# A change to a kernel

A Trainium2 kernel in raw Bass. Each change is traced through the code before it is run; then its result is given, and at the end why.

## The inputs

From the reference program:

~~~python
D_MODEL = 1024
BATCH = 1
SEQ = 512
DEPTH = 1
CHUNK = 64
Q_BLOCK = 128
ROPE_THETA = 10000.0
NORM_EPS = 1e-6
DA_HEADS = 4
DA_QK_DIM = 64
DA_V_DIM = 2 * DA_QK_DIM
DA_WIDTH = DA_HEADS * DA_V_DIM
HG_HEADS = 4
HG_DIM = 128
HG_WIDTH = HG_HEADS * HG_DIM
RW_HEADS = 8
RW_DIM = 64
RW_WIDTH = RW_HEADS * RW_DIM
RW_DECAY_LORA = 64
RW_A_LORA = 64
RW_V_LORA = 32
RW_GATE_LORA = 128
RW_GN_EPS = 64e-5
RW_COLS = (RW_WIDTH, RW_WIDTH, RW_WIDTH, RW_DECAY_LORA, RW_A_LORA, RW_GATE_LORA)
RW_SHIFT_WIDTH = sum(RW_COLS)
RW_SPLIT_IDX = tuple(np.cumsum(RW_COLS)[:-1].tolist())
N_BRANCHES = 3
FFN_HIDDEN = -(-8 * D_MODEL // (3 * 256)) * 256
ADA_WIDTH = 6 * D_MODEL
COL_SIZES = (
    2 * DA_HEADS * DA_QK_DIM, 2 * DA_HEADS * DA_QK_DIM, DA_WIDTH,
    HG_WIDTH, HG_WIDTH, HG_WIDTH, HG_WIDTH,
    RW_SHIFT_WIDTH,
    N_BRANCHES * D_MODEL,
)
IN_COLS = sum(COL_SIZES)
SPLIT_IDX = tuple(np.cumsum(COL_SIZES)[:-1].tolist())
~~~

The reference program's inputs, by name, type and shape:

~~~text
x: float32 [1, 512, 1024]
c: float32 [1, 1024]
positions: int32 [1, 512]
ada_w: float32 [1, 1024, 6144]
ada_b: float32 [1, 6144]
norm_mix_w: float32 [1, 1024]
norm_ffn_w: float32 [1, 1024]
w_in: float32 [1, 1024, 8448]
da_lambda: float32 [1, 4, 64]
da_subln_w: float32 [1, 128]
hg_lb: float32 [1, 512]
hg_norm_w: float32 [1, 128]
rw_mu: float32 [1, 1792]
rw_w0: float32 [1, 512]
rw_w2: float32 [1, 64, 512]
rw_a0: float32 [1, 512]
rw_a2: float32 [1, 64, 512]
rw_g2: float32 [1, 128, 512]
rw_k_k: float32 [1, 512]
rw_k_a: float32 [1, 512]
rw_r_k: float32 [1, 8, 64]
rw_gn_w: float32 [1, 512]
rw_gn_b: float32 [1, 512]
rw_v0: float32 [0, 512]
rw_v1: float32 [0, 512, 32]
rw_v2: float32 [0, 32, 512]
w_branch_a: float32 [1, 512, 1024]
w_branch_b: float32 [1, 512, 1024]
w_branch_c: float32 [1, 512, 1024]
w_out: float32 [1, 1024, 1024]
ffn_w_in: float32 [1, 1024, 5632]
ffn_w_out: float32 [1, 2816, 1024]
final_norm_w: float32 [1024]
~~~

## The kernel

This version passes the check below. Parts that the changes do not touch are left out, as marked.

~~~python
from contextlib import ExitStack
import concourse.bass as bass
from concourse import mybir
F32 = mybir.dt.float32
F32R = mybir.dt.float32r
U8 = mybir.dt.uint8
BF16 = mybir.dt.bfloat16
I32 = mybir.dt.int32
ALU = mybir.AluOpType
ACT = mybir.ActivationFunctionType
AX_X = mybir.AxisListType.X
P = 128
D = 1024
T = 512
KC = D // P
# ... lines 16 to 32 left out
C_ID, C_ONES, C_FREQ, C_EPS, C_GEPS, C_HPI, N_FIRST = 0, 128, 256, 257, 258, 259, 260
# ... lines 34 to 36 left out
EARLY = [
# ... lines 38 to 41 left out
    + [(("rw fin", k), n) for k, n in enumerate((1, 1, 4, 2, 2))]
# ... lines 43 to 59 left out
def stretch(place):
    total = 0
    for number, places in enumerate(EARLY):
        end = total + sum(n for _, n in places)
        for name, n in places:
            if name == place:
                return number, total, end
            total += n
    raise KeyError(place)
# ... lines 69 to 80 left out
def panel_stream(w_in, ada_w, wbr, w_out, f_in, f_out):
# ... lines 82 to 87 left out
    rw = [("w", stationary(w_in, RW_U + 256 * n)) for n in range(7)]
# ... lines 89 to 95 left out
    at_hg, at_da = (panels_before(stretch(place)[1]) for place in ("rw end", "hg end"))
# ... lines 97 to 113 left out
def panel_slots():
# ... lines 115 to 120 left out
    for m, slot in enumerate(slots):
# ... lines 122 to 137 left out
def bank_plan():
# ... lines 139 to 158 left out
    stretch_end = [0] + [stretch(place)[1] for place in ("rw end", "hg end", "da end")]
# ... lines 160 to 179 left out
    b.add("rw bonus")
    b.rotate(4)
    def inverse_start(n):
        for ab in range(2):
# ... lines 184 to 196 left out
        for ab in range(1 if n == PAIRS - 1 else 2):
# ... lines 198 to 206 left out
        last = c == PAIRS - 1
# ... lines 208 to 290 left out
        for which in range(2):
# ... lines 292 to 301 left out
def panel_ends():
    ends = [("bank", ("rw", 2 * n + 1)) for n in range(7)]
    early = [("bank", ("early", 2 * q + 1)) for q in range(N_EARLY // 2)]
    at_hg, at_da = (panels_before(stretch(place)[1]) for place in ("rw end", "hg end"))
# ... lines 306 to 314 left out
def build(nc, x, ada_w, w_in, wba, wbb, wbc, w_out, f_in, f_out, w2, a2, g2,
# ... lines 316 to 318 left out
    with ExitStack() as ctx:
# ... lines 320 to 332 left out
        masks = sb("masks", [P, 64 * LEVELS + 32 * BLOCK_MASKS], U8)
# ... lines 334 to 365 left out
        R = at("R", 16, [P, 4, T])
        K = at("K", 24, [P, 4, T])
        V = at("V", 32, [P, 4, T])
        A = at("A", 40, [P, 4, T])
        B = at("B", 48, [P, 4, T])
# ... lines 371 to 381 left out
        shifted = at("shifted", 80, [P, 32, 65])
        cum = at("cum", 88.125, [P, 4, T])
# ... lines 384 to 386 left out
        AR = at("AR", 0, [P, 4, 8, 2, 64])
        BK = at("BK", 72, [P, 4, 8, 2, 64])
# ... lines 389 to 392 left out
        UV = [at(f"UV{p}", 24 + 4 * p, [P, 2, 4, 2, 64]) for p in range(2)]
# ... lines 394 to 430 left out
        sg += [nc.alloc_sbuf_tensor_at(f"sg{2 + n}", [P, 3, 2, T], F32, offset=place)[:, :, :, :] for n, place in enumerate(h_place)]
        br = [at("br0", 12, [P, 2, T])[:, :, :], at("br1", 72, [P, 2, T])[:, :, :]]
        br += [nc.alloc_sbuf_tensor_at(f"br{2 + n}", [P, 2, T], F32, offset=place + 12 * 1024)[:, :, :]
               for n, place in enumerate(h_place)]
# ... lines 435 to 453 left out
        def sem(name):
            return ctx.enter_context(nc.semaphore(name))
# ... lines 456 to 474 left out
        s_dve_step = sem("dve_step")
# ... lines 476 to 484 left out
        s_hg_e_last = sem("hg_e_last")
        s_hg_e_left = sem("hg_e_left")
        s_hg_e_rel = sem("hg_e_rel")
        s_hg_hi = sem("hg_hi")
        s_hg_key = sem("hg_key")
        s_hg_last = sem("hg_last")
        s_hg_near = sem("hg_near")
        s_hg_q_b = sem("hg_q_b")
        s_hg_state = sem("hg_state")
        s_hg_lev = sem("hg_lev")
        s_hg_ln = sem("hg_ln")
        s_hg_ls_less_z = sem("hg_ls_less_z")
        s_hg_out = sem("hg_out")
        s_first_hi = sem("first_hi")
        s_first_low = sem("first_low")
        s_hg_rel = sem("hg_rel")
        s_hg_rstd = sem("hg_rstd")
        s_hg_split = sem("hg_split")
        s_hg_sq = sem("hg_sq")
        s_lam_dot = sem("lam_dot")
        s_lam_exp = sem("lam_exp")
        s_lambda_in = sem("lambda_in")
        s_lora_in = sem("lora_in")
        s_masks = sem("masks")
        s_masks_in = sem("masks_in")
        s_max = sem("max")
        s_merged = sem("merged")
        s_mg_hi = sem("mg_hi")
        s_mg_sum = sem("mg_sum")
        s_normed = sem("normed")
        s_x_normed = sem("x_normed")
        s_panel_hi = sem("panel_hi")
        s_panel_taken = sem("panel_taken")
        s_panel_used = sem("panel_used")
# ... lines 519 to 524 stand in the diff
        s_rw_hi = sem("rw_hi")
        s_rw_k_k = sem("rw_k_k")
        s_rw_kk2 = sem("rw_kk2")
        s_rw_lora = sem("rw_lora")
        s_rw_norm = sem("rw_norm")
        s_rw_norm_hi = sem("rw_norm_hi")
        s_rw_norm_lo = sem("rw_norm_lo")
        s_rw_bonus_hi = sem("rw_bonus_hi")
        s_rw_select = sem("rw_select")
        s_rw_prev = sem("rw_prev")
        s_rw_rkk = sem("rw_rkk")
        s_rw_rstd = sem("rw_rstd")
        s_rw_split = sem("rw_split")
        s_rw_sq = sem("rw_sq")
        s_rw_state = sem("rw_state")
        s_rw_sums = sem("rw_sums")
        s_rw_values = sem("rw_values")
        s_rw_zero = sem("rw_zero")
        s_rw_x = sem("rw_x")
        s_rw_xt = sem("rw_xt")
        s_rw_first = sem("rw_first")
        s_rw_blocks = sem("rw_blocks")
        s_stored = sem("stored")
        s_spilled = [sem("spilled0"), sem("spilled1")]
        s_z_in, s_hq_in, s_hg_in = sem("z_in"), sem("hq_in"), sem("hg_in")
        s_q_in, s_k_in = sem("q_in"), sem("k_in")
        s_hg_silu = sem("hg_silu")
        s_gates_in = [sem(f"gates_in{j}") for j in range(4)]
        s_branch_in = [sem(f"branch_in{j}") for j in range(4)]
        s_gated = sem("gated")
        s_u_prev_zero = sem("u_prev_zero")
        s_vectors_in = sem("vectors_in")
        s_x_again = sem("x_again")
        s_x_in = [sem(f"x_in{tb}") for tb in range(TB)]
# ... lines 559 to 562 left out
        def up(semaphore):
            counts[semaphore.name] = counts.get(semaphore.name, 0) + 1
            return counts[semaphore.name]
        def bank_of(*use):
            return psum[plan.of[use][0]]
        def full(*use):
            bank, k = plan.of[use]
            return bank_full[bank], k + 1
        def free_sem(*use):
            return bank_free[plan.of[use][0]]
# ... lines 573 to 575 left out
        weights = [n for n, (kind, _) in enumerate(panels) if kind == "w"]
        ends = panel_ends()
        assert len(ends) == len(weights)
        first_at = [i for i, (kind, _) in enumerate(panels) if kind == "first"]
        streamed = [i for i, (kind, _) in enumerate(panels) if kind != "first"]
# ... lines 581 to 599 left out
        def loaded(eng, n):
# ... lines 601 to 604 left out
            place, uses = raw_place(n)
            eng.wait_ge(raw_loaded[place], 16 * uses)
            a, cols = panels[n][1].shape[1:]
            return raw[:, place, 0:a * cols]
        def spilled(u):
            return s_spilled[u % 2], 16 * (u // 2 + 1)
        def split_by(place):
            number, part, end_ = stretch(place)
# ... lines 613 to 623 left out
        ident = cst[:, C_ID:C_ID + P]
# ... lines 625 to 634 left out
        HALF = (slice(0, 64), slice(64, 128))
        QUARTER = tuple(slice(32 * q, 32 * q + 32) for q in range(4))
        def chunks(tile):
            return tile[:, :, :].rearrange("p a (c t) -> p (a c) t", t=64)
        O = AR[:, :, :, :, :].rearrange("p a c w t -> p (a c) w t")[:, :, 0, :]
        def o_rows(hl):
            return O[:, 8 * hl:8 * hl + 8, :]
# ... lines 642 to 649 left out
        def _(sp):
# ... lines 651 to 654 left out
            for n, (kind, src) in enumerate(panels):
                if kind == "first":
                    f = first_at.index(n)
                    if f >= COND:
                        cond_released(sp, f - COND)
                    sp.dma_start(cond[f % COND][:, :, :], src).then_inc(s_cond_in[f], 16)
                    continue
                place = raw_place(n)[0]
                if taken_by(n) > RAW:
                    sp.wait_ge(s_panel_taken, taken_by(n) - RAW)
                if taken_by(n) - RAW == taken_by(weights[in_place]):
                    slot_released(sp, in_place)
                a, cols = src.shape[1:]
                dst = raw[:, place, 0:a * cols].rearrange("p (a n) -> p a n", a=a)
                sp.dma_start(dst, src).then_inc(raw_loaded[place], 16)
            for tb in range(TB):
                for n in range(2):
                    cols_ = slice(n * T, n * T + T)
                    sp.wait_ge(s_y_ready, 2 * tb + n + 1)
                    sp.dma_start(out[tb * P:tb * P + P, cols_], y[:, tb, cols_]).then_inc(s_stored, 16)
            sp.wait_ge(s_stored, 16 * 2 * TB)
        @block.gpsimd
        def _(pool):
            pool.wait_ge(*full("row", 7))
            pool.dma_start(cst[:, N_FIRST:NCONST], consts[:, N_FIRST:NCONST]).then_inc(s_constants_late, 16)
            pool.dma_start(lev_f32[:, :], levels).then_inc(s_masks_in, 16)
            def gate_bias(g):
                pool.dma_start(gate_row[:, g, :], gate_b[3 * D * g + 2 * D:3 * D * g + 3 * D].rearrange(
                    "(a n) -> a n", a=1).to_broadcast([P, D])).then_inc(s_gate_bias_in, 16)
            gate_bias(0)
            pool.dma_start(lora_w[0:64, 0, :], w2).then_inc(s_lora_in, 16)
            pool.dma_start(lora_w[64:128, 0, :], a2).then_inc(s_lora_in, 16)
            pool.dma_start(lora_w[:, 1, :], g2).then_inc(s_lora_in, 16)
            pool.wait_ge(s_masks_in, 16)
            nc.gpsimd.tensor_copy(masks[:, :], lev_f32[:, :]).then_inc(s_masks, 1)
            pool.wait_ge(s_masks, up(s_masks))
# ... lines 691 to 696 stand in the diff
            pool.dma_start(lam_in[:, :], lam.rearrange("(a n) -> a n", a=1).to_broadcast([P, 256])
                           ).then_inc(s_lambda_in, 16)
            def reload(dst, u, n, arrived):
                pool.wait_ge(*spilled(u + n - 2))
                pool.wait_ge(*spilled(u + n - 1))
                pool.dma_start(dst, early_out[u:u + n].rearrange("u p t -> p u t")).then_inc(arrived, 16)
            def whole_inverse(n):
                if n >= 2:
                    pool.wait_ge(*full("rw u", n - 2, 1))
                pool.wait_ge(s_rw_xt, (RW_LEVELS - 2) * (n + 1))
                blocks_ = bcast(XB[:, :, :].unsqueeze(2), P, 8, 2, 32)
                own = bcast(cst[:, C_PAR:C_PAR + 2].unsqueeze(1).unsqueeze(3), P, 8, 2, 32)
                nc.gpsimd.tensor_tensor(XT[n % 2][:, :, :].rearrange("p h (b t) -> p h b t", b=2), blocks_, own, ALU.mult)\
                    .then_inc(s_rw_blocks, 1)
                pool.wait_ge(s_rw_blocks, up(s_rw_blocks))
            for c in range(PAIRS):
                if c >= 2:
                    pool.wait_ge(*full("rw o", c - 2))
                for g in range(2):
                    nc.gpsimd.memset(UV[c % 2][HALF[1 - g], :, :, g, :], 0.0).then_inc(s_rw_zero, 1)
                    pool.wait_ge(s_rw_zero, up(s_rw_zero))
                if c:
                    whole_inverse(c - 1)
            whole_inverse(PAIRS - 1)
            pool.wait_ge(*full("rw o", PAIRS - 1))
            reload(Z[:, :, :], E_Z, 4, s_z_in)
            reload(Hg[:, :, :], E_HG, 4, s_hg_in)
            pool.wait_ge(*freed("rw bv", 3))
            reload(Hq[:, :, :], E_HQ, 4, s_hq_in)
            def reload_rotated(dst, u, arrived):
                pool.wait_ge(*spilled(u + 2))
                pool.wait_ge(*spilled(u + 3))
                for to in range(0, P, 32):
                    from_ = to + 32 if to % 64 == 0 else to - 32
# ... lines 731 to 739 left out
            for j, ready in enumerate((("early", E_RW + 7), ("da pt", 4 * TB - 1), ("early", N_EARLY - 1), None)):
# ... lines 741 to 751 left out
        def _(act):
# ... lines 753 to 757 left out
            def split_hi():
# ... lines 759 to 762 left out
                src = loaded(act, weights[m])
# ... lines 764 to 767 left out
                do(hi_slots[slots[m]][:, 0:src.shape[1]], src, ACT.Copy).then_inc(s_panel_hi, 1)
                act.wait_ge(s_panel_hi, up(s_panel_hi))
            evicted = [0]
            def evict(place):
                for part in early_parts()[:stretch(place)[1]]:
# ... lines 773 to 779 left out
                    do(stage[:, u % 2, :], bank_of("early", u)[:, :], ACT.Copy).then_inc(free_sem("early", u), 1)
                    act.wait_ge(*freed("early", u))
                    act.dma_start(early_out[u], stage[:, u % 2, :]).then_inc(s_spilled[u % 2], 16)
            def early(place):
                evict(place)
                while split_next[0] < split_by(place):
                    split_hi()
            def norm_root(k, tb, src, dst):
# ... lines 788 to 791 left out
                do(dst[:, tb, :], src[:, tb, :], ACT.Square, accum_out=col(SS + tb)).then_inc(s_act_step, 1)
# ... lines 793 to 796 left out
            def norm_scaled(k, tb, src, dst):
                act.wait_ge(s_rstd, TB * k + tb + 1)
                do(dst[:, tb, :], src[:, tb, :], ACT.Copy, scale=col(RSTD + tb)).then_inc(s_normed, 1)
                act.wait_ge(s_normed, up(s_normed))
            def norm(k, tb, src, dst):
                norm_root(k, tb, src, dst)
                norm_scaled(k, tb, src, dst)
            def row(f):
# ... lines 805 to 807 left out
                do(ada_acc[:, f % 2, 0, :], bank_of("row", f)[:, 0:256], ACT.Copy).then_inc(free_sem("row", f), 1)
                act.wait_ge(*freed("row", f))
            def first_h(kc):
# ... lines 811 to 817 left out
                do(hhi[:, kc, :], h_tmp[:, kc % 2, :], ACT.Copy).then_inc(s_h_hi, 1)
                act.wait_ge(s_h_hi, up(s_h_hi))
            def second_h(n):
# ... lines 821 to 829 left out
                do(second_half(hhi, n), second_ring(n), ACT.Copy).then_inc(s_h_hi, 1)
# ... lines 831 to 837 left out
            def split_first_half():
                m = split_next[0]
                do(hi_slots[slots[m]][:, 0:1024], loaded(act, weights[m])[:, 0:1024], ACT.Copy).then_inc(s_first_hi, 1)
                act.wait_ge(s_first_hi, up(s_first_hi))
            def split_rest():
                m = split_next[0]
                split_next[0] += 1
                do(hi_slots[slots[m]][:, 1024:2048], loaded(act, weights[m])[:, 1024:2048], ACT.Copy).then_inc(s_panel_hi, 1)
# ... lines 846 to 867 left out
            for n in range(7):
                if 0 < n < 6:
                    split_hi()
                for b in (2 * n, 2 * n + 1):
# ... lines 872 to 877 left out
                    do(u_prev[:, b % 2, 1:T + 1], ps[:, :], ACT.Copy, scale=vc[:, V_MU + b:V_MU + b + 1])\
# ... lines 879 to 886 left out
            for c in range(4):
                act.wait_ge(*full("rw w", c))
                ps = bank_of("rw w", c)
                do(decay[:, c, :], ps[:, :], ACT.Sigmoid, bias=vc[:, V_W0 + c:V_W0 + c + 1]).then_inc(free_sem("rw w", c), 1)
                act.wait_ge(*freed("rw w", c))
                act.wait_ge(*full("rw a", c))
                ps = bank_of("rw a", c)
                if c == 0:
                    act.wait_ge(s_rw_k_k, 4)
                do(B[:, c, :], ps[:, :], ACT.Sigmoid, bias=vc[:, V_A0 + c:V_A0 + c + 1]).then_inc(free_sem("rw a", c), 1)
                act.wait_ge(*freed("rw a", c))
            early("rw kk")
            do(squares[:, :, :], A[:, :, :], ACT.Square).then_inc(s_rw_kk2, 1)
            act.wait_ge(s_rw_kk2, up(s_rw_kk2))
            early(("rw kn", 0))
            act.wait_ge(*freed("rw kk"))
            do(norms[:, :], norms[:, :], ACT.Sqrt).then_inc(s_rw_norm, 1)
            act.wait_ge(s_rw_norm, up(s_rw_norm))
            act.wait_ge(s_rw_recip, 1)
            do(norm_hi[:, :], norms[:, :], ACT.Copy).then_inc(s_rw_norm_hi, 1)
            act.wait_ge(s_rw_norm_hi, up(s_rw_norm_hi))
            early(("rw kn", 1))
            act.wait_ge(s_rw_sums, 4)
            do(shifted[:, :, 1:65], chunks(cum), ACT.Exp, scale=-DECAY).then_inc(s_rw_e_r, 1)
            act.wait_ge(s_rw_e_r, up(s_rw_e_r))
            do(col(FAC, 32), chunks(cum)[:, :, 63], ACT.Exp, scale=-DECAY).then_inc(s_rw_factor, 1)
            act.wait_ge(s_rw_factor, up(s_rw_factor))
            do(cum[:, :, :], cum[:, :, :], ACT.Exp, scale=DECAY).then_inc(s_rw_e_bk, 1)
            act.wait_ge(s_rw_e_bk, up(s_rw_e_bk))
            for x_ in range(2):
                early(("rw sums", 0, x_))
            act.wait_ge(*full("rw bonus"))
            do(bonus_hi[:, :], bank_of("rw bonus")[0:8, :], ACT.Copy).then_inc(s_rw_bonus_hi, 1)
            act.wait_ge(s_rw_bonus_hi, up(s_rw_bonus_hi))
            for n, x_ in ((1, 0), (1, 1), (2, 0)):
                early(("rw sums", n, x_))
# ... lines 923 to 932 stand in the diff
                do(LX[:, :, :], by_block(bank_of("rw t", n, i)), ACT.Copy).then_inc(free_sem("rw t", n, i), 1)
                act.wait_ge(*freed("rw t", n, i))
            def take_keys(c, ab):
                act.wait_ge(*full("rw kb", c, ab))
                do(KBtok[ab][:, :], bank_of("rw kb", c, ab)[:, :], ACT.Copy).then_inc(free_sem("rw kb", c, ab), 1)
                act.wait_ge(*freed("rw kb", c, ab))
            def take_r(c, ab):
                act.wait_ge(*full("rw r", c, ab))
                do(rhs_u[:, :], bank_of("rw r", c, ab)[:, 0:256], ACT.Copy, scale=-1.0).then_inc(free_sem("rw r", c, ab), 1)
                act.wait_ge(*freed("rw r", c, ab))
            def take_u(c, ab):
                act.wait_ge(*full("rw u", c, ab))
                new = bank_of("rw u", c, ab)[:, 0:256].rearrange("p (h t) -> p h t", h=4)
                do(UV[c % 2][HALF[1], ab, :, 0, :], new[HALF[1]], ACT.Copy).then_inc(s_rw_values, 1)
                act.wait_ge(s_rw_values, up(s_rw_values))
                do(UV[c % 2][HALF[0], ab, :, 1, :], new[HALF[0]], ACT.Copy).then_inc(free_sem("rw u", c, ab), 1)
                act.wait_ge(*freed("rw u", c, ab))
            def take_o(c):
                act.wait_ge(*full("rw o", c))
                do(AR[:, :, 2 * c:2 * c + 2, 0, :], bank_of("rw o", c)[:, :].rearrange("p (h s t) -> p h s t", h=4, s=2),
                   ACT.Copy).then_inc(free_sem("rw o", c), 1)
                act.wait_ge(*freed("rw o", c))
            take_values(0)
            early("rw pro")
            for i in range(1, 4):
                take_t(0, i)
                early(("rw first", i))
                early(("rw lev", i))
            take_t(0, 4)
            take_values(1)
            early(("rw lev", 4))
            take_t(0, 5)
            take_keys(0, 0)
            take_keys(0, 1)
# ... lines 967 to 1006 left out
            do(chunks(epi), O, ACT.Square).then_inc(s_rw_sq, 1)
# ... lines 1008 to 1020 left out
            do(oc_hi[:, :, :], epi2[:, :, :], ACT.Copy).then_inc(s_rw_hi, 1)
# ... lines 1022 to 1036 left out
            for tb in range(TB):
                act.wait_ge(*full("hg v", tb))
                ps = bank_of("hg v", tb)
                do(Hv[:, tb, :], ps[:, :], ACT.Copy).then_inc(free_sem("hg v", tb), 1)
# ... lines 1041 to 1070 left out
            for ab, rows in enumerate(HALF):
                do(ST[rows, :, :, 64 * ab:64 * ab + 64], near[rows, :, :, :], ACT.Copy).then_inc(s_hg_near, 1)
                act.wait_ge(s_hg_near, up(s_hg_near))
            do(ST[HALF[1], :, :, 0:64].rearrange("p c h t -> p (c h) t"),
               bcast(cst[HALF[1], C_ONES:C_ONES + 64].unsqueeze(1), 64, 16, 64), ACT.Copy, scale=0.0).then_inc(s_hg_near, 1)
            act.wait_ge(s_hg_near, up(s_hg_near))
            for half in range(2):
                act.wait_ge(*full("hg x", half))
                ps = bank_of("hg x", half)
                do(ST[HALF[0], 2 * half:2 * half + 2, :, 64:128], ps[HALF[0], :].rearrange("p (c h t) -> p c h t", c=2, h=4),
                   ACT.Copy).then_inc(free_sem("hg x", half), 1)
# ... lines 1082 to 1084 left out
            for c in range(TB - 1):
                act.wait_ge(*full("hg tok", c))
                do(k_tok[:, c, :], bank_of("hg tok", c)[:, :], ACT.Copy).then_inc(free_sem("hg tok", c), 1)
# ... lines 1088 to 1090 left out
            for c in range(TB):
# ... lines 1092 to 1095 left out
                do(q_lev[:, :, c * P:c * P + P], ps[:, :].rearrange("p (h t) -> p h t", h=4), ACT.Copy)\
# ... lines 1097 to 1115 left out
            for h in range(4):
                do(ob_hi[:, h, :], q_lev[:, h, :], ACT.Copy).then_inc(s_hg_hi, 1)
# ... lines 1118 to 1120 left out
            def value(tb):
                act.wait_ge(*full("da v", tb))
                ps = bank_of("da v", tb)
                do(v_tok[:, tb, :], ps[:, :], ACT.Copy).then_inc(free_sem("da v", tb), 1)
# ... lines 1125 to 1127 left out
            for t_ in range(4 * TB + 5):
# ... lines 1129 to 1141 left out
                if 1 <= t_ <= 4 * TB:
# ... lines 1143 to 1145 left out
                    do(probT[(t_ - 1) % 2][:, 0:n], ps[:, 0:n], ACT.Copy).then_inc(free_sem("da pt", t_ - 1), 1)
# ... lines 1147 to 1149 left out
                if h >= 0 and t_ % 4 == 1:
# ... lines 1151 to 1154 left out
                    do(att[:, :], ps[:, :], ACT.Copy).then_inc(free_sem("da o", h), 1)
# ... lines 1156 to 1167 left out
                if h >= 0 and t_ % 4 == 0:
                    act.wait_ge(s_da_out, h + 1)
                    do(oa_hi[:, h, :], att[:, :], ACT.Copy).then_inc(s_da_hi, 1)
# ... lines 1171 to 1178 left out
            for j in range(4):
# ... lines 1180 to 1183 left out
                for m in range(2):
                    act.wait_ge(s_mg_sum, 2 * j + m + 1)
                    do(mg_hi[:, 2 * j + m, :], mg[:, m, :], ACT.Copy).then_inc(s_mg_hi, 1)
# ... lines 1187 to 1213 left out
            for j in range(FFN // 256):
                for k in range(2):
# ... lines 1216 to 1218 left out
                    do(d_hi[:, kk % DOWN, :], hid[:, kk, :], ACT.Copy).then_inc(s_d_hi, 1)
# ... lines 1220 to 1236 left out
        def _(dve):
            v = nc.vector
            stream_next, split_next, taken = [0], [0], [0]
            def tt(out_, a, b, op):
                return v.tensor_tensor(out_, a, b, op)
# ... lines 1242 to 1247 left out
            def ada_sum(n, i):
                src = loaded(dve, i).rearrange("p (k n) -> p k n", k=KC)
                if ADA.index(n) >= 2:
                    dve.wait_ge(*full("ada", ADA[ADA.index(n) - 2]))
                for k in range(KC):
                    acc = ada_acc[:, ada_slot(n), k % 2, :]
                    if k < 2:
                        ts(acc, src[:, k, :], ca[:, k:k + 1], ALU.mult).then_inc(s_ada_step, 1)
                        step = up(s_ada_step)
                    elif k < KC - 1:
                        dve.wait_ge(s_ada_step, step - 1)
                        stt(acc, src[:, k, :], ca[:, k:k + 1], acc, ALU.mult, ALU.add).then_inc(s_ada_step, 1)
                        step = up(s_ada_step)
                    else:
                        dve.wait_ge(s_ada_step, step)
                        stt(acc, src[:, k, :], ca[:, k:k + 1], acc, ALU.mult, ALU.add).then_inc(s_panel_taken, 1)
# ... lines 1264 to 1280 left out
            def take_low():
# ... lines 1282 to 1284 left out
                src = loaded(dve, i)
                dve.wait_ge(s_panel_hi, m + 1)
                n = src.shape[1]
                tt(lo_slots[slots[m]][:, 0:n], src, hi_slots[slots[m]][:, 0:n].bitcast(F32), ALU.subtract)\
# ... lines 1289 to 1302 left out
            def early(place):
                while split_next[0] < split_by(place):
# ... lines 1305 to 1354 left out
            def low_first_half():
                hi, lo, src = (tile[:, 0:1024] for tile in (hi_slots[slots[split_next[0]]], lo_slots[slots[split_next[0]]],
                                                            loaded(dve, weights[split_next[0]])))
                dve.wait_ge(s_first_hi, split_next[0] + 1)
                tt(lo, src, hi.bitcast(F32), ALU.subtract).then_inc(s_first_low, 1)
                dve.wait_ge(s_first_low, up(s_first_low))
            def low_rest():
                m = split_next[0]
                split_next[0] += 1
                hi, lo, src = (tile[:, 1024:2048] for tile in (hi_slots[slots[m]], lo_slots[slots[m]],
                                                               loaded(dve, weights[m])))
                dve.wait_ge(s_panel_hi, m + 1)
                tt(lo, src, hi.bitcast(F32), ALU.subtract).then_inc(s_panel_taken, 1)
# ... lines 1368 to 1389 left out
            for n in range(7):
                for b in (2 * n, 2 * n + 1):
                    dve.wait_ge(s_rw_prev, b + 1)
                    ps = bank_of("rw", b)
                    dst = (R[:, b, :] if b < 4 else K[:, b - 4, :] if b < 8 else V[:, b - 8, :] if b < 12
                           else lora_in[:, :] if b == 12 else gate_lo[:, :])
                    stt(dst, ps[:, :], col(OM_MU + b), u_prev[:, b % 2, 0:T], ALU.mult, ALU.add)\
                        .then_inc(free_sem("rw", b), 1)
# ... lines 1398 to 1403 left out
            for c in range(4):
                ts(A[:, c, :], K[:, c, :], vc[:, V_KK + c:V_KK + c + 1], ALU.mult).then_inc(s_rw_k_k, 1)
# ... lines 1406 to 1412 left out
            v.memset(shifted[:, :, 0:1], 1.0).then_inc(s_dve_step, 1)
            dve.wait_ge(s_dve_step, up(s_dve_step))
            for c in range(4):
                dve.wait_ge(*freed("rw w", c))
                v.tensor_tensor_scan(cum[:, c, :], restart[:, :], decay[:, c, :], 0.0, ALU.mult, ALU.add)\
                    .then_inc(s_rw_sums, 1)
                dve.wait_ge(s_rw_sums, up(s_rw_sums))
            for c in range(4):
                dve.wait_ge(*freed("rw a", c))
                ts(kfac[:, c, :], B[:, c, :], vc[:, V_KA + c:V_KA + c + 1], ALU.mult, col(OM_KA + c), ALU.add)\
                    .then_inc(s_dve_step, 1)
                dve.wait_ge(s_dve_step, up(s_dve_step))
            tt(K[:, :, :], K[:, :, :], kfac[:, :, :], ALU.mult).then_inc(s_dve_step, 1)
            dve.wait_ge(s_dve_step, up(s_dve_step))
            dve.wait_ge(*full("rw kk"))
            ts(norms[:, :], bank_of("rw kk")[0:8, :], 1e-24, ALU.max).then_inc(free_sem("rw kk"), 1)
            dve.wait_ge(*freed("rw kk"))
            def bonus_product(c):
                stt(decay[:, c, :], R[:, c, :], vc[:, V_RK + c:V_RK + c + 1], K[:, c, :], ALU.mult, ALU.mult)\
                    .then_inc(s_rw_rkk, 1)
                dve.wait_ge(s_rw_rkk, up(s_rw_rkk))
            bonus_product(0)
            bonus_product(1)
            dve.wait_ge(s_rw_norm, 1)
            v.reciprocal(norms[:, :], norms[:, :]).then_inc(s_rw_recip, 1)
            dve.wait_ge(s_rw_recip, up(s_rw_recip))
            bonus_product(2)
            dve.wait_ge(s_rw_norm_hi, 1)
            tt(norm_lo[:, :], norms[:, :], norm_hi[:, :].bitcast(F32), ALU.subtract).then_inc(s_rw_norm_lo, 1)
            dve.wait_ge(s_rw_norm_lo, up(s_rw_norm_lo))
            for x_ in range(2):
                early(("rw kn", x_))
            bonus_product(3)
            for c in range(4):
                dve.wait_ge(*full("rw kn", c))
                tt(A[:, c, :], A[:, c, :], bank_of("rw kn", c)[:, :], ALU.mult).then_inc(free_sem("rw kn", c), 1)
                dve.wait_ge(*freed("rw kn", c))
            for x_ in range(2):
                early(("rw sums", 0, x_))
            tt(B[:, :, :], A[:, :, :], B[:, :, :], ALU.mult).then_inc(s_dve_step, 1)
            dve.wait_ge(s_dve_step, up(s_dve_step))
            queries = AR[:, :, :, :, :].rearrange("p a c w t -> p (a c) w t")
# ... lines 1455 to 1462 stand in the diff
            dve.wait_ge(s_rw_bonus_hi, 1)
            tt(bonus_lo[:, :], bank_of("rw bonus")[0:8, :], bonus_hi[:, :].bitcast(F32), ALU.subtract)\
                .then_inc(free_sem("rw bonus"), 1)
# ... lines 1466 to 1478 stand in the diff
                return ap.rearrange("p (h t) -> p h t", h=4)
            def lmask(i, rows=slice(0, P)):
                return bcast(lev32[rows, i, :].unsqueeze(1), rows.stop - rows.start, 8, 32)
            def angles(x_):
                dst = ang[:, x_, :]
                if x_:
                    dve.wait_ge(s_positions_in, 16)
                    v.tensor_copy(ang[:, 2, :], pos_i[:, :]).then_inc(s_dve_step, 1)
                    dve.wait_ge(s_dve_step, up(s_dve_step))
                    ts(ang[:, 2, :], ang[:, 2, :], cst[:, C_FREQ:C_FREQ + 1], ALU.mult).then_inc(s_dve_step, 1)
                    dve.wait_ge(s_dve_step, up(s_dve_step))
                ts(turns[:, :], ang[:, 2, :], 1.0 / TWO_PI, ALU.mult, 0.0 if x_ else 0.25, ALU.add)\
                    .then_inc(s_dve_step, 1)
                dve.wait_ge(s_dve_step, up(s_dve_step))
                ts(turns[:, :], turns[:, :], ROUND, ALU.add).then_inc(s_dve_step, 1)
                dve.wait_ge(s_dve_step, up(s_dve_step))
                ts(turns[:, :], turns[:, :], ROUND, ALU.subtract).then_inc(s_dve_step, 1)
                dve.wait_ge(s_dve_step, up(s_dve_step))
                stt(dst, turns[:, :], -TURN[0], ang[:, 2, :], ALU.mult, ALU.add).then_inc(s_dve_step, 1)
                dve.wait_ge(s_dve_step, up(s_dve_step))
                stt(dst, turns[:, :], -TURN[1], dst, ALU.mult, ALU.add).then_inc(s_dve_step, 1)
                dve.wait_ge(s_dve_step, up(s_dve_step))
                stt(dst, turns[:, :], -TURN[2], dst, ALU.mult, ALU.add).then_inc(s_dve_step, 1)
                dve.wait_ge(s_dve_step, up(s_dve_step))
                ts(dst, dst, 0.0 if x_ else TWO_PI / 4, ALU.add).then_inc(s_dve_step, 1)
                dve.wait_ge(s_dve_step, up(s_dve_step))
                ts(dst, dst, 3.1415925, ALU.min, -3.1415925, ALU.max).then_inc(s_angles, 1)
                dve.wait_ge(s_angles, up(s_angles))
            id8 = bcast(cst[:, C_ID32:C_ID32 + 32].unsqueeze(1), P, 8, 32)
            fac = col(FAC, 32).rearrange("p (a c) -> p a c", c=8)
            def begin_inverse(n):
                v.tensor_copy(XB[:, :, :], id8).then_inc(s_dve_step, 1)
                dve.wait_ge(s_dve_step, up(s_dve_step))
# ... lines 1512 to 1519 left out
                for q, rows in enumerate(QUARTER):
                    own, g = slice(32 * (q % 2), 32 * (q % 2) + 32), 1 - q // 2
                    v.copy_predicated(XB[rows, :, :], lmask(0, rows), SC[n % 2][rows, g, :, own]).then_inc(s_rw_first, 1)
# ... lines 1523 to 1598 left out
            for c in range(4):
                dve.wait_ge(*full("rw bv", c))
                ps = bank_of("rw bv", c)
                tt(epi2[:, c, :], V[:, c, :], ps[:, :], ALU.mult).then_inc(free_sem("rw bv", c), 1)
# ... lines 1603 to 1606 left out
            tt(O, O, chunks(epi), ALU.mult).then_inc(s_dve_step, 1)
# ... lines 1608 to 1614 left out
            tt(O, O, chunks(epi2), ALU.add).then_inc(s_dve_step, 1)
# ... lines 1616 to 1879 left out
        def _(pe):
# ... lines 1881 to 1893 left out
            def mm(out_, lhsT, rhs, start=True, stop=True):
                return t.matmul(out_, lhsT, rhs, start=start, stop=stop, skip_group_check=True)
# ... lines 1896 to 1948 left out
            def transposes(kcs):
                pe.wait_ge(s_x_normed, TB)
                for kc in kcs:
                    ps = begin("h", 0, kc)
                    for tb in range(TB):
                        last = t.transpose(ps[:, tb * P:tb * P + P], x_norm[:, tb, kc * P:kc * P + P], ident)
                    end(last, "h", 0, kc)
            def second_transposes(q, kcs):
                pe.wait_ge(s_normed, 2 * q + 2)
                for kc in kcs:
                    ps = begin("h", 1, q, kc)
                    for x_ in range(2):
                        last = t.transpose(ps[:, x_ * P:x_ * P + P], x1_norm[:, 2 * q + x_, kc * P:kc * P + P], ident)
                    end(last, "h", 1, q, kc)
            early_slot = [0]
            def early(place):
                inputs = {"h": (hhi, hlo), "rw": (oc_hi, oc_lo)}
                number, at, _ = stretch(place)
                for part in range(at, at + dict(EARLY[number])[place]):
# ... lines 1968 to 1985 left out
            def row(f):
                src = loaded(pe, first_at[f]).rearrange("p (k n) -> p k n", k=KC)
                ps = begin("row", f)
                for k in range(KC):
                    rows = slice(32 * (k % 4), 32 * (k % 4) + 32)
                    last = mm(ps[rows, 0:256], ca_wide[:, k, :], src[:, k, :], k < 4, k >= KC - 4)
                end(last, "row", f)
            def unit_part(slot, n, tiles, kcs):
                for kc in kcs:
                    pe.wait_ge(s_h_lo, kc + 1)
                    for m, ps in enumerate(tiles):
# ... lines 1997 to 2007 left out
            def constants_alone(count):
                for _ in range(count):
                    mm(units[0][0][:, 0:256], ident, cst[:, 0:256])
# ... lines 2011 to 2054 left out
            early("rw lora")
            pe.wait_ge(s_lora_in, 48)
            pe.wait_ge(s_rw_lora, 1)
            for c in range(4):
                ps = begin("rw w", c)
                end(mm(ps[:, :], lora_w[0:64, 0, c * P:c * P + P], lora_in[0:64, :]), "rw w", c)
                ps = begin("rw a", c)
                end(mm(ps[:, :], lora_w[64:128, 0, c * P:c * P + P], lora_in[64:128, :]), "rw a", c)
            early("rw kk")
            pe.wait_ge(s_rw_kk2, 1)
            ps = begin("rw kk")
            for c in range(4):
                last = mm(ps[0:8, :], cst[:, C_SEL + 8 * c:C_SEL + 8 * c + 8], squares[:, c, :], c == 0, c == 3)
            end(last, "rw kk")
            for x_ in range(2):
                early(("rw kn", x_))
            pe.wait_ge(s_rw_select, 1)
            pe.wait_ge(s_rw_norm_lo, 1)
            for c in range(4):
                if c == 2:
                    early("rw kn mid")
                ps = begin("rw kn", c)
                mm(ps[:, :], select[:, P * c:P * c + P], norm_hi[:, :], True, False)
                end(mm(ps[:, :], select[:, P * c:P * c + P], norm_lo[:, :], False, True), "rw kn", c)
            for x_ in range(2):
                early(("rw sums", 0, x_))
            pe.wait_ge(s_rw_rkk, 4)
            ps = begin("rw bonus")
            for c in range(4):
                last = mm(ps[0:8, :], cst[:, C_SEL + 8 * c:C_SEL + 8 * c + 8], decay[:, c, :], c == 0, c == 3)
            end(last, "rw bonus")
            for n, x_ in ((1, 0), (1, 1), (2, 0)):
                early(("rw sums", n, x_))
            def rows64(tile, g, hl, chunk):
# ... lines 2089 to 2099 stand in the diff
                    ps = [begin("rw sc", n, ab, g) for g in range(2)]
                    for hl in range(4):
                        for g in range(2):
                            last = mm(ps[g][:, P * hl:P * hl + P], rows64(BK, g, hl, 2 * n + ab), rows64(AR, g, hl, 2 * n + ab))
                            if hl == 3:
                                end(last, "rw sc", n, ab, g)
            def level_t(n, i):
                if i == 1:
                    pe.wait_ge(s_rw_x, n + 1)
                else:
                    pe.wait_ge(*freed("rw p", n, i - 1))
                ps = begin("rw t", n, i)
                for item in range(8):
                    cols_ = slice(32 * item, 32 * item + 32)
                    if i < RW_LEVELS - 1:
                        for q, rows in enumerate(QUARTER):
                            own, g = slice(32 * (q % 2), 32 * (q % 2) + 32), 1 - q // 2
                            last = mm(ps[rows, cols_], SC[n % 2][rows, g, item, own], X[rows, item, :])
                        continue
                    for half in range(2):
                        upper, lower = QUARTER[2 * half], QUARTER[2 * half + 1]
                        last = mm(ps[lower, cols_], SC[n % 2][upper, 1 - half, item, 32:64], X[upper, item, :])
                end(last, "rw t", n, i)
            def level_p(n, i):
                pe.wait_ge(*freed("rw t", n, i))
                if i > 1:
                    pe.wait_ge(s_rw_xt, (RW_LEVELS - 2) * n + i - 1)
                if i < RW_LEVELS - 1:
                    ps = begin("rw p", n, i)
                    for head in range(8):
                        for rows in QUARTER:
                            last = mm(ps[rows, 32 * head:32 * head + 32], XB[rows, head, :], LX[rows, head, :])
                    end(last, "rw p", n, i)
# ... lines 2133 to 2139 left out
            def keys_by_token(c, ab):
                ps = begin("rw kb", c, ab)
                for hl in range(4):
                    last = t.transpose(ps[:, hl * P:hl * P + P],
                                       BK[:, hl, 2 * c + ab, :, :].rearrange("p w t -> p (w t)"), ident)
                end(last, "rw kb", c, ab)
            def head_cols(hl, g):
                return slice(P * hl + 64 * g, P * hl + 64 * g + 64)
            def read_values(c, ab):
# ... lines 2149 to 2153 left out
                for hl in range(4):
                    for g in range(2):
                        mm(ps[HALF[1 - g], 64 * hl:64 * hl + 64], SC[c % 2][:, g, 4 * ab + hl, 0:64], UV[c % 2][:, ab, hl, g, :],
                           hl == 0, False)
            def read_state(c, ab):
                ps = bank_of("rw r", c, ab)
                pe.wait_ge(s_rw_state, 2 * c + ab + 1)
                for hl in range(4):
                    for g in range(2):
                        last = mm(ps[HALF[1 - g], 64 * hl:64 * hl + 64], AR[HALF[g], hl, 2 * c + ab, 0, :], M[HALF[g], hl, :],
                                  False, True)
                end(last, "rw r", c, ab)
            def out_cols(hl, ab):
                return slice(P * hl + 64 * ab, P * hl + 64 * ab + 64)
            def out_state(c, ab):
                ps = bank_of("rw o", c) if ab else begin("rw o", c)
                for hl in range(4):
                    for g in range(2):
                        mm(ps[HALF[g], out_cols(hl, ab)], M[HALF[g], hl, :], AR[HALF[g], hl, 2 * c + ab, 1, :],
                           ab == 0 and hl == 0, False)
            def out_chunk(c, ab):
                ps = bank_of("rw o", c)
                for hl in range(4):
                    for g in range(2):
                        last = mm(ps[HALF[g], out_cols(hl, ab)], UV[c % 2][:, ab, hl, g, :],
                                  SC[c % 2][:, g, 4 * ab + hl, 64:128], False, True)
                if ab:
                    end(last, "rw o", c)
            def new_values(c, ab):
                pe.wait_ge(s_rw_blocks, c + 1)
                pe.wait_ge(*freed("rw pt", c, RW_LEVELS - 1))
                pe.wait_ge(*freed("rw r", c, ab))
                ps = begin("rw u", c, ab)
                for hl in range(4):
                    for g in range(2):
                        rows, cols_ = HALF[1 - g], slice(64 * hl, 64 * hl + 64)
                        last = mm(ps[rows, cols_], XT[c % 2][rows, 4 * ab + hl, :], rhs_u[rows, cols_])
                end(last, "rw u", c, ab)
            def write_state(c, ab):
                pe.wait_ge(*freed("rw u", c, ab))
                pe.wait_ge(*freed("rw kb", c, ab))
                ps = begin("rw m", c, ab)
                for hl in range(4):
                    for g in range(2):
                        last = mm(ps[HALF[g], 64 * hl:64 * hl + 64], KBtok[ab][:, head_cols(hl, g)], UV[c % 2][:, ab, hl, g, :])
                end(last, "rw m", c, ab)
            def last_levels(n, fourth, between, fifth):
                early(fourth)
                level_t(n, 4)
                if n + 1 < PAIRS:
                    values_by_token(n + 1)
                early(between)
                level_p(n, 4)
                early(fifth)
                level_t(n, 5)
                for ab in range(1 if n == PAIRS - 1 else 2):
# ... lines 2210 to 2215 stand in the diff
            for i in range(1, 4):
                level_t(0, i)
                early(("rw first", i))
                level_p(0, i)
                if i < 3:
                    early(("rw lev", i))
            last_levels(0, ("rw lev", 3), ("rw lev", 4), ("rw lev", 5))
            for c in range(PAIRS - 1):
                n = c + 1
                start_inverse(n)
                early(("rw loop", c, 0))
                read_values(c, 0)
                read_state(c, 0)
                out_state(c, 0)
                early(("rw loop", c, 1))
                new_values(c, 0)
                level_t(n, 1)
                early(("rw loop", c, 2))
                write_state(c, 0)
                out_chunk(c, 0)
                level_p(n, 1)
                read_values(c, 1)
                early(("rw loop", c, 3))
                read_state(c, 1)
                out_state(c, 1)
                level_t(n, 2)
                early(("rw loop", c, 4))
                new_values(c, 1)
                level_p(n, 2)
                write_state(c, 1)
                out_chunk(c, 1)
                early(("rw loop", c, 5))
                level_t(n, 3)
                if n + 1 < PAIRS:
# ... lines 2250 to 2306 left out
            for lev in range(LEVELS):
# ... lines 2308 to 2317 left out
                for half in range(2):
                    ps = begin("hg sc", lev, half)
                    for c in range(2):
                        for h in range(4):
                            for ab, rows in enumerate(HALF):
                                toks = slice((4 * half + 2 * c + ab) * 64, (4 * half + 2 * c + ab) * 64 + 64)
                                last = mm(ps[rows, 256 * c + 64 * h:256 * c + 64 * h + 64], k_[:, h, toks], q[:, h, toks])
# ... lines 2325 to 2328 left out
            for half in range(2):
                ps = begin("hg x", half)
                for c in range(2):
                    for h in range(4):
                        t0 = (2 * half + c) * P
                        last = mm(ps[HALF[0], 256 * c + 64 * h:256 * c + 64 * h + 64], k_lev[:, h, t0:t0 + 64],
# ... lines 2335 to 2339 left out
            for c in range(TB - 1):
                ps = begin("hg tok", c)
                for h in range(4):
                    last = t.transpose(ps[:, h * P:h * P + P], Hk[:, h, c * P:c * P + P], ident)
# ... lines 2344 to 2374 left out
            def scores(t_):
# ... lines 2376 to 2378 left out
                for m, rows in enumerate(HALF):
                    mm(ps[m][:, 0:n], qk[rows, 0, h, i * P:i * P + P], qk[rows, 1, h, 0:n], True, False)
                for m, rows in enumerate(HALF):
                    end(mm(ps[m][:, n - P:n], causal[rows, 0:P], causal[rows, P:2 * P], False, True), "da s", t_, m)
# ... lines 2383 to 2388 left out
            for t_ in range(4 * TB + 3):
# ... lines 2390 to 2407 left out
                if t_ < 4 * TB:
                    pe.wait_ge(s_da_p, t_ + 1)
                    ps = begin("da pt", t_)
                    for j in range(t_ % TB + 1):
                        last = t.transpose(ps[:, j * P:j * P + P], prob[:, t_ % 3, 0, j * P:j * P + P], ident)
                    end(last, "da pt", t_)
            pe.wait_ge(s_da_lo, 4)
            for j in range(4):
                for g, source in enumerate(((oa_hi, oa_lo), (ob_hi, ob_lo))):
# ... lines 2417 to 2420 left out
            for half in range(2):
                slot = next_panel()
                for tb, ps in enumerate(tiles):
# ... lines 2424 to 2446 left out
            def first_units(q, kcs):
                toks = slice(256 * q, 256 * q + 256)
                for kc in kcs:
                    pe.wait_ge(s_h_lo, 8 + 8 * q + kc + 1)
                    for m, ps in enumerate(first):
# ... lines 2452 to 2549 left out
~~~

## The check

Each version is built for the chip and then run in the instruction-level simulator with its race detector on. The run must end, and the outputs must be finite and agree with the reference within bounds. A version can fail by a data race, a semaphore race, a deadlock, NaN or inf, wrong values, a read of memory that it has not written, or a refusal by the build. The simulator fills memory that was never written with NaN and refuses most reads of bytes that still belong to an earlier tile.

## Change 1, to the kernel above

~~~diff
--- before.py
+++ after.py
@@ -519,6 +519,8 @@
         s_positions_in = sem("positions_in")
         s_roped = sem("roped")
         s_rw_e_bk = sem("rw_e_bk")
+        s_rw_keys = sem("rw_keys")
+        s_rw_queries = sem("rw_queries")
         s_rw_e_r = sem("rw_e_r")
         s_rw_factor = sem("rw_factor")
         s_rw_recip = sem("rw_recip")
@@ -691,6 +693,13 @@
             pool.wait_ge(s_constants_late, 16)
             nc.gpsimd.tensor_copy(select[:, :], cst[0:8, C_SELT:C_SELT + T]).then_inc(s_rw_select, 1)
             pool.wait_ge(s_rw_select, up(s_rw_select))
+            pool.wait_ge(s_rw_e_bk, 1)
+            pool.wait_ge(s_rw_queries, 1)
+            pool.wait_ge(*full("rw bonus"))
+            keys = BK[:, :, :, :, :].rearrange("p a c w t -> p (a c) w t")
+            for g, rows in enumerate(HALF):
+                nc.gpsimd.tensor_tensor(keys[rows, :, g, :], chunks(K)[rows], chunks(cum)[rows], ALU.mult).then_inc(s_rw_keys, 1)
+                pool.wait_ge(s_rw_keys, up(s_rw_keys))
             pool.wait_ge(s_rw_state, 1)
             pool.dma_start(pos_i[:, :], positions.rearrange("(a n) -> a n", a=1).to_broadcast([P, T])
                            ).then_inc(s_positions_in, 16)
@@ -923,10 +932,14 @@
             def take_values(n):
                 act.wait_ge(*full("rw v", n))
                 ps = bank_of("rw v", n)
-                values = ps[:, :].rearrange("p (s h t) -> p s h t", s=2, h=4)
-                do(UV[n % 2][HALF[0], :, :, 0, :], values[HALF[0]], ACT.Copy).then_inc(s_rw_values, 1)
-                act.wait_ge(s_rw_values, up(s_rw_values))
-                do(UV[n % 2][HALF[1], :, :, 1, :], values[HALF[1]], ACT.Copy).then_inc(free_sem("rw v", n), 1)
+                values = ps[:, :].rearrange("p (h g t) -> p h g t", h=4, g=2)
+                for ab in range(2):
+                    for g in range(2):
+                        last = ab == 1 and g == 1
+                        do(UV[n % 2][HALF[g], ab, :, g, :], values[HALF[ab], :, g, :], ACT.Copy)\
+                            .then_inc(free_sem("rw v", n) if last else s_rw_values, 1)
+                        if not last:
+                            act.wait_ge(s_rw_values, up(s_rw_values))
                 act.wait_ge(*freed("rw v", n))
             def take_t(n, i):
                 act.wait_ge(*full("rw t", n, i))
@@ -1455,8 +1468,8 @@
             dve.wait_ge(s_rw_e_r, 1)
             tt(queries[:, :, 0, :], chunks(A), shifted[:, :, 0:64], ALU.mult).then_inc(s_dve_step, 1)
             dve.wait_ge(s_dve_step, up(s_dve_step))
-            tt(queries[:, :, 1, :], chunks(R), shifted[:, :, 1:65], ALU.mult).then_inc(s_dve_step, 1)
-            dve.wait_ge(s_dve_step, up(s_dve_step))
+            tt(queries[:, :, 1, :], chunks(R), shifted[:, :, 1:65], ALU.mult).then_inc(s_rw_queries, 1)
+            dve.wait_ge(s_rw_queries, up(s_rw_queries))
             for x_ in range(2):
                 early(("rw sums", 1, x_))
             dve.wait_ge(*full("rw bonus"))
@@ -1466,13 +1479,13 @@
             dve.wait_ge(*freed("rw bonus"))
             dve.wait_ge(s_rw_e_bk, 1)
             keys = BK[:, :, :, :, :].rearrange("p a c w t -> p (a c) w t")
-            for src, place in ((K, 0), (B, 1)):
-                for g, rows in enumerate(HALF):
-                    tt(keys[rows, :, place ^ g, :], chunks(src)[rows], chunks(cum)[rows], ALU.mult).then_inc(s_dve_step, 1)
-                    dve.wait_ge(s_dve_step, up(s_dve_step))
+            for g, rows in enumerate(HALF):
+                tt(keys[rows, :, 1 - g, :], chunks(B)[rows], chunks(cum)[rows], ALU.mult).then_inc(s_dve_step, 1)
+                dve.wait_ge(s_dve_step, up(s_dve_step))
             early(("rw sums", 2, 0))
             dve.wait_ge(s_rw_factor, 1)
             dve.wait_ge(s_masks, 1)
+            dve.wait_ge(s_rw_keys, 2)
             v.memset(M[:, :, :], 0.0).then_inc(s_rw_state, 1)
             dve.wait_ge(s_rw_state, up(s_rw_state))
             def four(ap):
@@ -2089,11 +2102,8 @@
                 return tile[HALF[g], hl, chunk, :, :].rearrange("p w t -> p (w t)")
             def values_by_token(n):
                 ps = begin("rw v", n)
-                for ab in range(2):
-                    for hl in range(4):
-                        for g, rows in enumerate(HALF):
-                            last = mm(ps[rows, 256 * ab + 64 * hl:256 * ab + 64 * hl + 64],
-                                      V[rows, hl, n * P + 64 * ab:n * P + 64 * ab + 64], ident[rows, rows])
+                for hl in range(4):
+                    last = t.transpose(ps[:, hl * P:hl * P + P], V[:, hl, n * P:n * P + P], ident)
                 end(last, "rw v", n)
             def start_inverse(n):
                 for ab in range(2):
@@ -2210,6 +2220,7 @@
                     keys_by_token(n, ab)
                 level_p(n, 5)
             pe.wait_ge(s_rw_state, 1)
+            pe.wait_ge(s_rw_keys, 2)
             values_by_token(0)
             start_inverse(0)
             early("rw pro")
~~~

### Trace

1. Inventory by hunk.
- Semaphores: `rw_keys` and `rw_queries` are added.
- Pool: after `select`, three waits, then two `tensor_tensor` into `keys[rows, :, g, :]` (BK) from K and cum, each incrementing `s_rw_keys`.
- ScalarE `take_values`: the bank view changes from `(s h t)` to `(h g t)`; four copies replace two, with three increments of `s_rw_values` and one free.
- VectorE queries: the second product increments `s_rw_queries` instead of `s_dve_step`.
- VectorE keys: only the B half stays; a wait `s_rw_keys >= 2` stands before `v.memset(M...)`.
- PE `values_by_token`: 16 small matmuls become 4 transposes of 128 by 128.
- PE: a wait `s_rw_keys >= 2` before `values_by_token(0)`.

2. Semaphore values. `up(s_rw_keys)` runs only in the Pool loop and gives 1, then 2; both outside waiters ask for 2, the final value. `up(s_rw_queries)` gives 1, and Pool waits for 1. Pool alone increments the first and VectorE alone the second, each increment being waited on before the next. `s_dve_step` loses three increments, but its targets come from `up` and are renumbered together; every printed wait on it is on VectorE. The names are created before the blocks use them. The total of semaphores cannot be formed from the printed lines, and two more is small growth.

3. Are the places in BK the same? The old loop wrote `place ^ g`. For K (place 0), g=0 gives slot 0 and g=1 gives slot 1, which is `g`. For B (place 1), g=0 gives 1 and g=1 gives 0, which is `1 - g`. Each of the two w slots on both halves is written exactly once: K in slot 0 rows 0-63 and slot 1 rows 64-127, B in the other two. The Pool and VectorE writes run concurrently but share no byte. Shapes are `[64, 32, 64]` for output, K and cum.

4. Is the Pool instruction legal? BK, K and cum are all SBUF tiles from `at(...)`, so the Trainium skill's PSUM rule, under which GpSimd cannot touch PSUM, is not met. Both inputs and the output start on the same partition, 0 or 64. The two Pool products write different partitions and neither reads the other's output; each is waited on as well.

5. What does the early Pool write to BK destroy? BK is at 72 KiB with 4·8·2·64·4 = 16 KiB, so 72 to 88. `shifted` is 80 to 88.125, and cum starts at 88.125, clear of BK. The readers of `shifted` are the two query products. The first is waited on through `s_dve_step` and the second increments `s_rw_queries`; Pool's `wait_ge(s_rw_queries, 1)` puts both before the write. ScalarE's write of `shifted` comes before `s_rw_e_bk` with its own wait between. The column memset is earlier VectorE work.

6. The region 72 to 80 has owners whose offsets are left out. Suppose decay lies there: its last reader is PE's bonus group, ended by `end(last, "rw bonus")`, and Pool waits on `full("rw bonus")`. `kfac` was read by the K product, `norms` and A by VectorE work before the queries, `squares` and `norm_hi`/`norm_lo` by PE groups issued before the bonus; the skill says matmuls start and complete in program order. Does Pool miss a wait that VectorE had? VectorE also waited for `s_rw_bonus_hi` and wrote `bonus_lo` before its keys. These results must outlive the keys, both old and new versions, if used later, so nothing printed places them in BK. The left-out offsets are not guessed at.

7. Are Pool's inputs final? K's last write is `tt(K, K, kfac)`, waited on by VectorE before the queries, so `s_rw_queries` covers it. cum is exponentiated in place by ScalarE with `s_rw_e_bk`, directly waited on; the FAC read of cum stands before that.

8. Is K overwritten before Pool has read it? K is 24 to 32, and UV0 and UV1 lie at 24 and 28, exactly over K. Pool's own memsets of UV come after its waits on `s_rw_keys`. ScalarE writes UV only after `full("rw v", 0)`, and PE issues that group after `s_rw_keys >= 2`. VectorE's last printed reads of K, the bonus products, precede `s_rw_queries`. cum's bytes could be reused by later VectorE work, but M's memset and everything after it stand behind `wait_ge(s_rw_keys, 2)`.

9. Can a cycle form? Pool waits for ScalarE's exponent, VectorE's queries and PE's bonus. The bonus needs `s_rw_rkk` 4, from `bonus_product(3)`, before the queries. PE's earlier needs from Pool, `s_rw_select` and `s_lora_in` among them, are issued above the new block. VectorE's `s_masks` is also above it. VectorE then waits for keys, sets M, and Pool proceeds past `s_rw_state`; PE follows. No edge points backwards.

10. The transposes. V's partition is 64g + d. For n=0, hl=0 the input is `V[:, 0, 0:128]`, and the result has partition 64ab + token and column 128hl + 64g + d. For n=1, hl=3 the tokens are 128 to 255 and columns 384 to 511; for n=3 tokens end at 512. Four outputs fill one 2 KiB bank exactly. V and ident are fp32 tiles like the BK transposes; the output is an fp32 bank. The skill says a `first_mm` clears bits, not data, so successive transposes with nothing accumulating keep each other's values.

11. `take_values` against that layout. The view is h=4, g=2, t=64. Copy (ab, g) takes `values[HALF[ab], :, g, :]`, `[64, 4, 64]`, to `UV[HALF[g], ab, :, g, :]`, also `[64, 4, 64]`. The old form had put chunk ab, parity g on rows HALF[g] of the bank and copied to the same place in UV, so the contents agree: token on partition 64g + token, head hl, dim d. Pairs (0,1) and (1,0) move across halves, 0 to 64 and 64 to 0.

12. Is a copy with different start partitions allowed on ScalarE? The operand is one start address with a channel count, and both ends begin at a quadrant boundary with 64 channels. The skill states no equality of input and output partitions for ScalarE. That is not a full proof for ScalarE, so some doubt stays.

13. Release of the bank. Copies (0,0), (0,1), (1,0) increment `s_rw_values` and are waited on; (1,1) increments the free semaphore. So the free comes after all four reads. `take_u` uses the same `up`, and its targets shift by itself. The wait lines of `read_values` (2149 to 2153) are left out; if they count `s_rw_values` by constant they would see larger values, but no printed line does. UV's bytes written are the same set as before, so the memset halves and later reuse keep their order.

14. Weighing. No fault follows from the printed lines. The riskiest new access is Pool's write to BK over `shifted`, closed by `pool.wait_ge(s_rw_queries, 1)`, with its read of K under UV closed by `pe.wait_ge(s_rw_keys, 2)` and Pool's own order. Remaining doubt lies in the cross-half ScalarE copies and the unseen offsets. The forecast is that the version passes.

Verdict before the run: it passes the check (chance of passing: 90 in 100).

### Result

The version passed the check. It also gave the right result on a Trainium2 chip.

## Why change 1 passed

A near version failed with a data race:

~~~text
RaceCondition: Single-core race (core 0)
WRITE(M_100) without proper synchronization with prior op READ(cum_82) which is Pool instruction #14, but this WRITE is only synchronized with Pool instructions through #12.
Prior Instruction I-405 :  PL TensorTensor wait:S[bank1_full]>=12 out=[dt.float32@BK_87_set:[[4096, 64], [128, 32], [1, 64]]] in=[dt.float32@K_66_set:[[2048, 64], [1, 2048]], dt.float32@cum_82_set:[[2048, 64], [1, 2048]]] op=AluOpType.mult  update:S[rw_keys]++1
Current Instruction I-2762 : DVE Memset wait:S[masks]>=1 out=[dt.float32@M_100_set:[[256, 128], [1, 256]]] mode=Const constant=0  update:S[rw_state]++1
~~~

From that version to this one:

~~~diff
--- before.py
+++ after.py
@@ -1486,4 +1486,5 @@
             dve.wait_ge(s_rw_factor, 1)
             dve.wait_ge(s_masks, 1)
+            dve.wait_ge(s_rw_keys, 2)
             v.memset(M[:, :, :], 0.0).then_inc(s_rw_state, 1)
             dve.wait_ge(s_rw_state, up(s_rw_state))
~~~

The place that could most easily break is the reuse of `cum`'s bytes for `M`. Pool now reads `cum` in both K products, while VectorE goes on to `v.memset(M[:, :, :], 0.0)`. The near version's message shows the overlap, although `M`'s offset is not printed: a DVE Memset writing `M_100` (I-2762) races with the earlier READ of `cum_82` by I-405, Pool instruction #14, since VectorE is synchronized with Pool only through #12. The last wait printed there was `masks>=1`, which Pool signals before these products.

The versions differ in one line, `dve.wait_ge(s_rw_keys, 2)`. Each Pool product increments `s_rw_keys` at completion, so the value 2 means that both reads of `cum` are over before the memset. In the earlier kernel VectorE itself made all four key products and waited on `s_dve_step` after each.

The other order edges hold. `pool.wait_ge(s_rw_queries, 1)` keeps the BK write behind the reads of `shifted`, and `pe.wait_ge(s_rw_keys, 2)` keeps `start_inverse` from reading unfinished keys. The rule, that another engine's read must be waited on before its bytes are overwritten, comes from the message; the architecture page likewise says engines synchronize only through semaphores. The passing version also ran correctly on the chip.

The trace in hindsight. The forecast was right. Step 8 decided it: it asked whether `cum`'s bytes could be reused and closed that with `wait_ge(s_rw_keys, 2)` before the memset, which is the pair the near version's message names. Step 14 nevertheless ranked other accesses as riskiest.

Step 6 is false where it says "A by VectorE work before the queries": A is still read by the first query product, `tt(queries[:, :, 0, :], chunks(A), ...)`; that read is also over before `s_rw_queries`.

Step 6 rested on left-out offsets for 72 to 80 KiB, and step 13 on the left-out lines of `read_values`. The pass and the chip result settle both for this version, and also settle the doubt in step 12 about ScalarE copies from one half to the other.

To carry over. When a product moves to another engine, check every later overwrite of its inputs' bytes, under other tile names too, for a wait on the new engine's completion. Here that is the memset of `M` over `cum`, not only the readers of the product.
